# A change to a kernel

A Trainium2 kernel in raw Bass. Each change is traced through the code before it is run; then its result is given, and at the end why.

## The inputs

From the reference program:

~~~python
D_MODEL = 1024
BATCH = 1
SEQ = 512
DEPTH = 2
PLE_DIM = 256
HEAD_DIM = 64
N_Q_HEADS = 16
N_KV_HEADS = 4
Q_PER_KV = N_Q_HEADS // N_KV_HEADS
WINDOW = 128
BLOCK = 128
ROPE_THETA = 10000.0
ATT_Q = N_Q_HEADS * HEAD_DIM
ATT_KV = N_KV_HEADS * HEAD_DIM
RW_HEADS = 16
RW_HEAD = 64
RW_DIM = RW_HEADS * RW_HEAD
DECAY_RANK = 64
ICLR_RANK = 64
GATE_RANK = 160
RW_SHIFT_COLS = 3 * RW_DIM + DECAY_RANK + ICLR_RANK + GATE_RANK
D_IN = ATT_Q + 2 * ATT_KV + RW_SHIFT_COLS + 2 * D_MODEL
FFN_DIM = 2816
CONV_W = 3
NORM_EPS = 1e-6
GN_EPS = 64e-5
POOL_WINDOWS = (2, 4, 8, 16)
N_POOL_GROUPS = len(POOL_WINDOWS)
POOL_GROUP_DIM = D_MODEL // 8
POOL_DIM = N_POOL_GROUPS * POOL_GROUP_DIM
N_HEADS = D_MODEL // 128
QK_NOPE = 64
QK_ROPE = 32
V_DIM = 64
Q_LORA = 384
KV_LORA = 256
ATTN_DIM = N_HEADS * V_DIM
Q_BLOCK = 128
D_FF = 4 * D_MODEL
N_MOD = 6
EPS = 1e-6
IN_SPLITS = (POOL_DIM, Q_LORA, KV_LORA, QK_ROPE, D_MODEL, D_MODEL)
D_IN_2 = sum(IN_SPLITS)
def setup_inputs(seed=0):
    out = dict(first_inputs(seed))
    for name, value in second_inputs(seed + 1).items():
        if name != "x":
            out[name + "_2"] = value
    return out
def setup_inputs(seed=0):
    import zlib
    import numpy as np
    out = dict(_drawn_inputs(seed))
    spreads = {}
    factors = {'att_sinks': 4.512,
     'rw_gn_b': 5.179,
     'conv_b': 4.865,
     'ln1_g_2': 8.0,
     'ln2_g_2': 8.0,
     'b_ada_2': 6.409,
     'q_norm_g_2': 8.0,
     'w_uq_2': 5.505,
     'kv_norm_g_2': 8.0,
     'w_uk_2': 6.332,
     'pool_scale_2': 8.0,
     'final_g_2': 2.828}
    for name, (base, spread) in spreads.items():
        noise = np.random.default_rng([zlib.crc32(name.encode()), seed]).standard_normal(out[name].shape)
        drawn = base * np.exp(spread * noise) if base else spread * noise
        out[name] = __import__('jax').numpy.asarray(drawn.astype(out[name].dtype))
    for name, factor in factors.items():
        out[name] = (out[name] * factor).astype(out[name].dtype)
    return out
~~~

## The kernel

This version passes the check below. Parts that the changes do not touch are left out, as marked.

~~~python
from contextlib import ExitStack
import numpy as np
import concourse.bass as bass
from concourse import mybir
F32 = mybir.dt.float32
F32R = mybir.dt.float32r
I32 = mybir.dt.int32
BF16 = mybir.dt.bfloat16
ACT = mybir.ActivationFunctionType
ALU = mybir.AluOpType
AX = mybir.AxisListType
ADD, SUB, MUL, MAX = ALU.add, ALU.subtract, ALU.mult, ALU.max
P = 128
# ... lines 14 to 17 left out
LAYERS = 2
# ... lines 19 to 21 left out
LEAD = 2
PART = 8
GRING = 12
LOW_PIECES = 4
# ... lines 26 to 30 left out
PAIRS = 8
# ... lines 32 to 71 left out
        self.at = {n: i + 1 for i, n in enumerate(names)}
        self.first = {n: i + 1 for i, n in enumerate(first or names)}
# ... lines 74 to 80 left out
def clear_all(nc, numbers):
    first = 0
    for i, n in enumerate(numbers):
        if i + 1 == len(numbers) or numbers[i + 1] != n + 1:
            nc.multi_engine_barrier(mybir.ALL_ENGINES, sems_to_clear=range(numbers[first], n + 1))
            first = i + 1
# ... lines 87 to 93 left out
    at = WARM.index(name)
# ... lines 95 to 116 left out
def column_sums(pe, b, src, first, end):
    for c in range(BLK):
        for u in range(2):
            last = pe.matmul(b["ps"][half(u), b["norm_bank"], c:c + 1], src[:, c * P + 64 * u:c * P + 64 * u + 64],
                             b["c"]("ones")[:, 0:1], start=first and c == 0, stop=end, skip_group_check=True)
# ... lines 122 to 130 left out
        last = column_sums(pe, b, b["sq"][:, i % 2], False, i == KD - 1)
# ... lines 132 to 137 left out
        last = pe.transpose(b["rstd"][:, c * P:(c + 1) * P], rt[:, c:c + 1].broadcast_to([P, P]), b["c"]("ident"))
# ... lines 139 to 150 left out
def split_matmuls(pe, ps, left, right, n, start=True, stop=True):
    last = None
    for k in range(n):
        for i, (a, c) in enumerate(((0, 0), (0, 1), (1, 0))):
            last = pe.matmul(ps, left[a](k), right[c](k), start=start and k == 0 and i == 0,
                             stop=stop and k == n - 1 and i == 2)
    return last
def tiles_of(high, low):
    return (lambda k: high[:, k]), (lambda k: low[:, k])
def columns_of(unit, n, at=0, width=P, j=0, m=P):
    def part(x):
        w = x[:, at:at + n * width].rearrange("p (k n) -> p k n", k=n)
        return lambda k: w[:, k, j:j + m]
    return part(unit[0]), part(unit[1])
def weight_slot(b, u):
    return (u + b["slot0"]) % SLOTS
def raw_slot(b, u):
    return (u + b["raw0"]) % RAW
class Ring:
    def __init__(self, s, b):
        self.s, self.b, self.u = s, b, 0
    def take(self, pe):
        slot = weight_slot(self.b, self.u)
        self.u += 1
        if self.u > LEAD:
            pe.wait_ge(self.s["w_lo"], self.u - LEAD)
        return self.b["Whi"][:, slot], self.b["Wlo"][:, slot]
class HighParts:
    def __init__(self, s, b, freed):
        self.s, self.b, self.freed, self.u = s, b, freed, LEAD
    def upto(self, act, n):
        while self.u < min(n, len(self.freed) + self.b["leads"]):
            u = self.u
            act.wait_ge(self.s[f"w_in{u % RAW}"], 16 * (u // RAW))
            if u >= SLOTS:
                act.wait_ge(*self.freed[u - SLOTS])
            act.activation(self.b["Whi"][:, weight_slot(self.b, u)], self.b["raw"][:, raw_slot(self.b, u)], ACT.Copy).then_inc(self.s["w_hi"], 1)
# ... lines 188 to 196 stand in the diff
            last = pool.tensor_tensor(b["Wlo"][:, slot, part], b["raw"][:, raw_slot(b, u), part], b["Whi"][:, slot, part].bitcast(F32), SUB)
        last.then_inc(s["w_lo"], 1)
def stream_loads(sp, s, b, first, end, beside=None):
    for u in range(first, end):
        if u >= RAW + LEAD:
            sp.wait_ge(s["w_lo"], u - RAW - LEAD + 1)
        units, total = b["units"], b["units"].shape[0]
        sp.dma_start(b["raw"][:, raw_slot(b, u)], units[u] if u < total else b["next_units"][u - total]) \
# ... lines 205 to 210 stand in the diff
    sp.dma_start(b["ada"][:, m % ADA], ada[layer, m]) \
        .then_inc(s[f"ada_in{m % ADA}"], 16)
def mods_dve(dve, s, b, m):
    g, kp = m // ADA_N, m % ADA_N
    sums, made = b["ps"][:, MOD_BANK], b["macc"][:, g % 2]
# ... lines 216 to 238 left out
def split_act(act, s, name, b, high, n, shift=None, extra=None):
# ... lines 240 to 247 left out
def split_dve(dve, s, name, b, make, high, low, n, shift=None):
    def tile(i):
        if i >= 2:
            dve.wait_ge(s[name + "_lo"], i - 1)
        make(i, b["t2"][:, i % 2]).then_inc(s[name + "_t"], 1)
    tile(0)
    for i in range(n):
# ... lines 255 to 258 left out
        if shift:
            dve.scalar_tensor_tensor(out=low[:, i], in0=b["t2"][:, i % 2], scalar=shift(i), in1=high[:, i].bitcast(F32),
                                     op0=ADD, op1=SUB).then_inc(s[name + "_lo"], 1)
        else:
            dve.tensor_tensor(low[:, i], b["t2"][:, i % 2], high[:, i].bitcast(F32), SUB) \
# ... lines 264 to 267 left out
TURN1 = float(np.float32(6.28125))
TURN2 = float(np.float32(np.float64(TWO_PI - TURN1) // 2.0 ** -21 * 2.0 ** -21))
TURN3 = float(np.float32(TWO_PI - TURN1 - TURN2))
# ... lines 271 to 273 left out
def angle_steps(dve, s, b, name, freq, names):
# ... lines 275 to 277 left out
    for x in names:
        at = ANGLE(0, x)
        if x == "float":
            dve.wait_ge(s[name + "_pos"], 16)
            dve.tensor_copy(ang, pos).then_inc(step, 1)
            continue
# ... lines 284 to 304 left out
GEMM = Steps("r", "k", "w", "a", "g", "v", first=("k", "r", "w", "a", "g", "v"))
EV = Steps("r", "k", "w", "a", "g", "v", first=("k", "r", "w", "a", "g", "v"))
MIX = Steps("dk", "k", "dr", "r", "dv", "v")
PREP_V = Steps("c0", "c1", "c2", "c3", "kkr", "cx", "big", "rn", "kk", "b", "na", "nr", "kf", "ks", "rk",
               first=("kkr", "c0", "c1", "c2", "c3", "cx", "big", "rn", "kk", "b", "kf", "ks", "na", "nr", "rk"))
PREP_G = Steps("bt", "bh", "kt", "kh")
PREP_A = Steps("sqk", "en", "f", "ep", "epx", "rt", first=("sqk", "rt", "en", "f", "ep", "epx"))
# ... lines 312 to 319 left out
INV_A = Steps("d00", "d01", "d10", "d11", *[f"W{l}{h}" for l in range(1, LEVELS) for h in range(2)])
INV_V = Steps("i0", "X00", "i1", "X01", "t00", "T00", "t01", "T01", *[f"{m}{l}{h}" for l in range(1, LEVELS) for h in range(2) for m in "XT"
                              if not (m == "X" and l == LEVELS - 1)])
TAIL_P = Steps("GV", "U0", "U1", "N", "RY", *[f"S{g}" for g in range(1, STEPS)], "Y")
TAIL_A = Steps("GV", "U0", "U1", "S0", "M1", "M0", "YL0", "YL1")
TAIL_V = Steps("S1", "RY0", "S2", "RY1", *[f"S{g}" for g in range(3, STEPS)], "Y")
POST_P = Steps("mean", "var", "rr")
POST_A = Steps("sq", "sd")
POST_V = Steps("d", "rr", "rw", "yn", "ya", "o", "og", "yh", "yl")
RWKV_SEMS = ["lo_hi", "lo_lo", "prep_g", "y_out", "lo_mm", "lo_z", "lo_d", "lo_mix", "lo_act", "gemm_p", "gemm_ev", "mix", "prep_v", "prep_a",
             "ssq_p", "front_p", "front_a", "front_v", "inv_g", "inv_p", "inv_a", "inv_v",
             "tail_p", "tail_a", "tail_v", "post_p", "post_a", "post_v", "bonus_p", "bonus_v"]
T_BANK = (2, 3, 4, 5)
TR_BANK = {"trA": 4, "trB": 5, "trK": 6, "trV": 7}
BANK_U, BANK_S, BANK_RY, BANK_BONUS = 4, 2, 6, 6
M_AT = 4 * CB
G_BANK = {"r": 0, "k": 0, "v": 0, "g": 7, "w": 0, "a": 1}
START_BANK = {("g", 0, "k"): 3, ("g", 0, "g"): 4, ("g", 0, "w"): 5, ("g", 0, "a"): 7, ("g", 0, "r"): 0, ("g", 0, "v"): 1,
              ("ssq", 0): 2, ("rn", 0): 2, ("g", 1, "k"): 1}
FILL = {(PAIRS - 2, "r"): 0, (PAIRS - 2, "k"): 1, (PAIRS - 1, "v"): 2, (PAIRS - 1, "r"): 3, (PAIRS - 1, "k"): 4}
QEARLY = 6
def shared_order():
    order = [("lo", i) for i in range(3)]
# ... lines 343 to 363 left out
    banks, before, last = {}, {}, {}
    for key in order:
        if key[0] == "lo":
# ... lines 367 to 376 left out
        last[bank] = key
    return banks, before
SHARED, BEFORE = shared_order()
def freed_count(s, key):
    if key[0] == "lo":
        return s["lo_z"], key[1] + 1
    if key[0] == "q":
        return s["q_z"], key[1] + 1
    if key[0] == "g":
        return s["gemm_ev"], EV(key[1], key[2])
    if key[0] == "ssq":
        return s["prep_a"], PREP_A(key[1], "rt")
    if key[0] == "rn":
        return s["prep_v"], PREP_V(key[1], "kk")
# ... lines 391 to 404 left out
def half(h):
    return slice(64 * h, 64 * h + 64)
def vhalf(h):
    return slice(64 - 64 * h, 128 - 64 * h)
def block(c):
    return slice(CB * c, CB * c + CB)
def rwkv_gemm_pe(pe, s, b, ring, p, x, part=0, parts=1):
    if part == 0:
# ... lines 413 to 415 left out
    high, low = columns_of(ring.held, KD)
    at = n * part
    last = split_matmuls(pe, rwkv_bank(b, "g", p, x), (lambda k: high(at + k), lambda k: low(at + k)),
                         tiles_of(b["hh"][:, at:at + n], b["hl"][:, at:at + n]), n, start=part == 0, stop=part == parts - 1)
    if part == parts - 1:
        last.then_inc(s["gemm_p"], 1)
def early_query_pe(pe, s, b, ring, i, part=0, parts=1):
    if part == 0:
# ... lines 424 to 426 left out
    high, low = columns_of(ring.held, KD)
    at = n * part
    last = split_matmuls(pe, rwkv_bank(b, "q", i), (lambda k: high(at + k), lambda k: low(at + k)),
                         tiles_of(b["hh"][:, at:at + n], b["hl"][:, at:at + n]), n, start=part == 0, stop=part == parts - 1)
    if part == parts - 1:
# ... lines 432 to 435 left out
def rwkv_lora_pe(pe, s, b, ring, p):
    w = ring.take(pe)
    if p == 0:
        pe.wait_ge(s["lo_lo"], 3)
    banks = [claim(pe, s, b, "g", p, y) for y in "wa"]
    low = (b["loh"], b["lol"])
    for i, (a, c) in enumerate(((0, 0), (0, 1), (1, 0))):
        for h in range(2):
            last = pe.matmul(banks[h], w[a][half(h), h * P:(h + 1) * P], low[c][half(h), 0], start=i == 0, stop=i == 2)
            if i == 2:
                last.then_inc(s["gemm_p"], 1)
# ... lines 447 to 453 stand in the diff
            last = pe.matmul(ps[half(u), 2 * c:2 * c + 2], src[:, c * P + 64 * u:c * P + 64 * u + 64], b["c"]("bd")[:, 0:P:64],
                             start=True, stop=True)
    return last
def head_spread(pe, ps, wide, b):
    for c in range(BLK):
        last = pe.transpose(ps[:, c * P:(c + 1) * P], wide[:, c * P:(c + 1) * P], b["c"]("ident"))
# ... lines 460 to 464 left out
def rwkv_ssq_pe(pe, s, b, p):
    ps = claim(pe, s, b, "ssq", p)
    pe.wait_ge(s["prep_a"], PREP_A(p, "sqk"))
    head_sums(pe, ps, b["sqk"][:], b).then_inc(s["ssq_p"], 1)
def rwkv_rn_pe(pe, s, b, p):
    ps = claim(pe, s, b, "rn", p)
    pe.wait_ge(s["prep_v"], PREP_V(p, "rn"))
    head_spread(pe, ps, b["sqk"], b).then_inc(s["ssq_p"], 1)
def rwkv_turn_pe(pe, s, b, p, x):
    q = p % 2
    src, step = {"trA": (b["ar"][:, q, :, 0], "na"), "trB": (b["bh"], "bh"), "trK": (b["kh"], "kh"), "trV": (b["v"][:, q], "v")}[x]
    if x == "trA":
        pe.wait_ge(s["prep_v"], PREP_V(p, "na"))
        if p == 0:
            pe.wait_ge(s["gemm_ev"], EV(0, "v"))
        if p:
            pe.wait_ge(s["tail_a"], TAIL_A(p - 1, "U1"))
    elif x == "trV":
        pe.wait_ge(s["mix"], MIX(p, "v"))
# ... lines 484 to 486 left out
    else:
        pe.wait_ge(s["prep_g"], PREP_G(p, step))
# ... lines 489 to 493 left out
    ps = b["ps"][:, TR_BANK[x]]
    for c in range(BLK):
        blk = src[:, c] if x == "trA" else src[:, c * P:(c + 1) * P]
        last = pe.transpose(ps[:, c * P:(c + 1) * P], blk, b["c"]("ident"))
    last.then_inc(s["front_p"], 1)
def rwkv_front_pe(pe, s, b, p):
    q = p % 2
    pe.wait_ge(s["prep_v"], PREP_V(p, "nr"))
    if p:
        pe.wait_ge(s["tail_v"], TAIL_V(p - 1, f"S{STEPS - 1}"))
    for m, left in enumerate((b["bt"], b["kt"])):
        pe.wait_ge(s["prep_g"], PREP_G(p, ("bt", "kt")[m]))
# ... lines 506 to 515 left out
def rwkv_inv_pe(pe, s, b, p, amid, between):
    def into(u, bank, c, left, right):
        return pe.matmul(b["ps"][half(u), bank, block(c)], left[:, block(c)], right[:, block(c)], start=True, stop=True)
    for l in range(1, LEVELS):
# ... lines 520 to 548 left out
        for h in range(2):
            pe.wait_ge(s["inv_a"], INV_A(p, f"W{l}{h}"))
            pe.wait_ge(s["inv_v"], INV_V(p, f"T{l - 1}{h}"))
            if l == 1 and h and p + 1 < PAIRS:
                pe.wait_ge(s["gemm_ev"], EV(p + 1, "g"))
# ... lines 554 to 563 left out
def rwkv_tail_pe(pe, s, b, ring, p):
    def ahead(part, parts=8):
# ... lines 566 to 571 left out
    for h in range(2):
        if h == 0:
            pe.wait_ge(s["tail_a"], TAIL_A(p, "GV"))
            pe.wait_ge(s["prep_v"], PREP_V(p, "rk"))
# ... lines 576 to 645 left out
    ps = claim(pe, s, b, "post", p, x)
    if x == "mean":
        pe.wait_ge(s["tail_v"], TAIL_V(p, "Y"))
        last = pe.matmul(ps, b["c"]("bd"), b["y"][:], start=True, stop=True)
    elif x == "var":
        pe.wait_ge(s["post_a"], POST_A(p, "sq"))
        last = head_sums(pe, ps, b["ysq"], b)
    else:
        pe.wait_ge(s["post_v"], POST_V(p, "rw"))
        last = head_spread(pe, ps, b["ysq"], b)
    last.then_inc(s["post_p"], 1)
def unit1(p, x):
    return 3 + 4 * p + ("rkLv" if p else "krLv").index(x)
def rwkv_ev_act(act, s, b, p, names):
    for x in names:
        act.wait_ge(s["gemm_p"], GEMM(p, x))
        if x == "g":
            if p >= 3:
                act.wait_ge(s["post_v"], POST_V(p - 3, "og"))
            act.activation(b["gS"][:, p % 3], rwkv_bank(b, "g", p, "g"), ACT.Copy).then_inc(s["gemm_ev"], 1)
        elif x in "wa":
            dst, bias = {"w": (b["wS"], "w0"), "a": (b["aS"], "a0")}[x]
            if p:
                act.wait_ge(s["prep_v"], PREP_V(p - 1, "kf"))
            act.activation(dst[:], rwkv_bank(b, "g", p, x), ACT.Sigmoid, bias=b["p"](bias, p)).then_inc(s["gemm_ev"], 1)
        else:
            j = "rkv".index(x)
            if p:
                act.wait_ge(s["mix"], MIX(p - 1, x))
            act.activation(b["zp"][:, j, 1:TOK + 1], rwkv_bank(b, "g", p, x), ACT.Copy).then_inc(s["gemm_ev"], 1)
def rwkv_exps_act(act, s, b, p, names):
    ends = b["cum"][:].rearrange("p (g t) -> p g t", t=CB)[:, :, CB - 1]
    for x, dst, src, k in (("en", b["en"][:], b["cum"][:], DECAY), ("f", b["f"][:, p % 2], ends, -DECAY),
                           ("ep", b["cum"][:], b["cum"][:], -DECAY), ("epx", b["cm"][:], b["cm"][:], -DECAY)):
        if x in names:
            act.wait_ge(s["prep_v"], PREP_V(p, "cx" if x in ("ep", "epx") else "c3"))
            if x == "ep":
                act.wait_ge(s["prep_a"], PREP_A(p, "f"))
            act.activation(dst, src, ACT.Exp, scale=k).then_inc(s["prep_a"], 1)
def rwkv_prep_act(act, s, b, p):
    act.wait_ge(s["prep_v"], PREP_V(p, "kkr"))
    if p:
        act.wait_ge(s["ssq_p"], SSQ_P(p - 1, "rn"))
        act.wait_ge(s["prep_g"], PREP_G(p - 1, "kh"))
    act.activation(b["sqk"][:], b["kkr"][:], ACT.Square).then_inc(s["prep_a"], 1)
# ... lines 691 to 694 left out
def rwkv_root_act(act, s, b, p):
    act.wait_ge(s["ssq_p"], SSQ_P(p, "ssq"))
    act.activation(b["rtc"][:], rwkv_bank(b, "ssq", p)[:, 0:2 * BLK], ACT.Sqrt).then_inc(s["prep_a"], 1)
def rwkv_front_act(act, s, b, p, x):
    act.wait_ge(s["front_p"], FRONT_P(p, x))
    ps = b["ps"][:, TR_BANK[x]]
# ... lines 701 to 706 left out
def score_part(b, i, rows=slice(0, P)):
# ... lines 708 to 760 left out
def rwkv_post_act(act, s, b, p):
    act.wait_ge(s["post_v"], POST_V(p, "d"))
    if p:
        act.wait_ge(s["y_out"], 32 * p)
# ... lines 765 to 769 left out
def rwkv_mix_dve(dve, s, b, p, names="rkv"):
    dst = {"r": b["r"][:], "k": b["k"][:], "v": b["v"][:, p % 2]}
    for x in names:
        j = "rkv".index(x)
        step = b["dz"][:, 2 if p == 0 and x == "r" else j]
        dve.wait_ge(s["gemm_ev"], EV(p, x))
        if p and j < 2:
            dve.wait_ge(s["prep_g"], PREP_G(p - 1, ("bt", "kt")[j]))
        if p == 0 and x == "v":
            dve.wait_ge(s["mix"], MIX(0, "r"))
        dve.tensor_tensor(step, b["zp"][:, j, 0:TOK], b["zp"][:, j, 1:TOK + 1], SUB).then_inc(s["mix"], 1)
        dve.wait_ge(s["mix"], MIX(p, "d" + x))
        dve.scalar_tensor_tensor(out=dst[x], in0=step, scalar=b["p"]("mu", 3 + 8 * j + p),
                                 in1=b["zp"][:, j, 1:TOK + 1], op0=MUL, op1=ADD).then_inc(s["mix"], 1)
# ... lines 784 to 787 left out
def rwkv_scan_dve(dve, s, b, p, blocks=range(BLK)):
    if 0 in blocks:
        dve.wait_ge(s["gemm_ev"], EV(p, "w"))
        if p:
            dve.wait_ge(s["prep_a"], PREP_A(p - 1, "epx"))
    for c in blocks:
        dve.tensor_tensor_scan(out=b["cum"][:, c * P:(c + 1) * P], data0=b["c"]("reset"), data1=b["wS"][:, c * P:(c + 1) * P],
                               initial=0.0, op0=MUL, op1=ADD).then_inc(s["prep_v"], 1)
def rwkv_prep1_dve(dve, s, b, p):
    done = lambda x: dve.wait_ge(s["prep_v"], PREP_V(p, x))
    done("c3")
    dve.tensor_tensor(b["cm"][:], b["cum"][:], b["wS"][:], SUB).then_inc(s["prep_v"], 1)
def rwkv_kk_dve(dve, s, b, p):
    dve.wait_ge(s["mix"], MIX(p, "k"))
    dve.tensor_scalar(b["kkr"][:], b["k"][:], b["p"]("kk", p), None, MUL).then_inc(s["prep_v"], 1)
def rwkv_rn_dve(dve, s, b, p):
    done = lambda x: dve.wait_ge(s["prep_v"], PREP_V(p, x))
    dve.wait_ge(s["prep_a"], PREP_A(p, "rt"))
    dve.reciprocal(b["rtc"][:], b["rtc"][:]).then_inc(s["prep_v"], 1)
    done("big")
    dve.tensor_scalar(per_head(b["sqk"][:]), widened(b["rtc"]), 1e12, None, ALU.min).then_inc(s["prep_v"], 1)
def rwkv_prep2_dve(dve, s, b, p):
    done = lambda x: dve.wait_ge(s["prep_v"], PREP_V(p, x))
    dve.wait_ge(s["ssq_p"], SSQ_P(p, "rn"))
    dve.tensor_tensor(b["kkr"][:], b["kkr"][:], rwkv_bank(b, "rn", p), MUL).then_inc(s["prep_v"], 1)
    done("kk")
    dve.wait_ge(s["gemm_ev"], EV(p, "a"))
    dve.tensor_tensor(b["dz"][:, 0], b["kkr"][:], b["aS"][:], MUL).then_inc(s["prep_v"], 1)
def rwkv_turned_dve(dve, s, b, p):
    q = p % 2
    dve.wait_ge(s["prep_v"], PREP_V(p, "kk"))
    dve.wait_ge(s["prep_a"], PREP_A(p, "epx"))
    dve.scalar_tensor_tensor(out=b["ar"][:, q, :, 0], in0=chunks(b["kkr"][:]), scalar=-1.0, in1=chunks(b["cm"][:]),
                             op0=MUL, op1=MUL).then_inc(s["prep_v"], 1)
    dve.wait_ge(s["mix"], MIX(p, "r"))
    dve.tensor_tensor(b["ar"][:, q, :, 1], chunks(b["r"][:]), chunks(b["cum"][:]), MUL).then_inc(s["prep_v"], 1)
def rwkv_prep_pool(pool, s, b, p, names="bk"):
# ... lines 825 to 827 left out
    for x, src, made, t, th in (("b", 0, "b", b["bt"], b["bh"]), ("k", 1, "ks", b["kt"], b["kh"])):
        if x not in names:
            continue
        pool.wait_ge(s["prep_v"], PREP_V(p, made))
        pool.wait_ge(s["prep_a"], PREP_A(p, "f"))
        pool.tensor_tensor(t[:], b["dz"][:, src], b["en"][:], MUL).then_inc(s["prep_g"], 1)
        pool.wait_ge(s["prep_g"], PREP_G(p, x + "t"))
        pool.tensor_tensor(blocks(th[:]), blocks(t[:]), f, MUL).then_inc(s["prep_g"], 1)
def rwkv_prep3_dve(dve, s, b, p):
    done = lambda x: dve.wait_ge(s["prep_v"], PREP_V(p, x))
    dve.tensor_scalar(b["dz"][:, 1], b["aS"][:], -1.0, b["p"]("ka", p), ADD, MUL).then_inc(s["prep_v"], 1)
    done("kf")
    dve.scalar_tensor_tensor(out=b["dz"][:, 1], in0=b["dz"][:, 1], scalar=1.0, in1=b["k"][:], op0=ADD, op1=MUL) \
        .then_inc(s["prep_v"], 1)
def rwkv_prep4_dve(dve, s, b, p):
    dve.wait_ge(s["prep_v"], PREP_V(p, "ks"))
    if p >= 2:
        dve.wait_ge(s["post_v"], POST_V(p - 2, "o"))
    dve.scalar_tensor_tensor(out=b["rk"][:, p % 2], in0=b["r"][:], scalar=b["p"]("rk", p), in1=b["dz"][:, 1], op0=MUL, op1=MUL) \
        .then_inc(s["prep_v"], 1)
# ... lines 848 to 933 left out
def rwkv_out_dve(dve, s, b, p, names):
    done = lambda x: dve.wait_ge(s["post_v"], POST_V(p, x))
    ps = rwkv_bank(b, "post", p, "rr")
# ... lines 937 to 950 left out
    if "yh" in names:
        done("og")
        if p:
            dve.wait_ge(s["y_out"], 32 * p)
        dve.tensor_copy(b["yh"][:], ps).then_inc(s["post_v"], 1)
    if "yl" in names:
        done("yh")
        dve.tensor_tensor(b["yl"][:], ps, b["yh"][:].bitcast(F32), SUB).then_inc(s["post_v"], 1)
def rwkv_store_act(act, s, b, p):
    act.wait_ge(s["post_v"], POST_V(p, "yl"))
    act.dma_start(b["park_yh"][p], b["yh"][:].bitcast(F32)).then_inc(s["y_out"], 16)
    act.dma_start(b["park_yl"][p], b["yl"][:].bitcast(F32)).then_inc(s["y_out"], 16)
def rwkv_pe(pe, s, b, ring):
# ... lines 964 to 966 left out
    split_product(pe, claim(pe, s, b, "lo", 2), w, b).then_inc(s["lo_mm"], 1)
# ... lines 968 to 972 left out
    for part in range(1, 4):
# ... lines 974 to 979 left out
    for p in range(PAIRS):
# ... lines 981 to 986 left out
        def amid(l):
# ... lines 988 to 1013 left out
def rwkv_act(act, s, b, high):
    def low_rank(i):
        act.wait_ge(s["lo_mm"], i + 1)
        act.activation(b["zp"][:, i, 1:TOK + 1], b["ps"][:, i], ACT.Copy).then_inc(s["lo_z"], 1)
    def bent(i, rows, func):
        act.wait_ge(s["lo_mix"], i + 1)
        act.activation(b["lo"][rows, i], b["lo"][rows, i], func).then_inc(s["lo_act"], 1)
    def low_high(i):
        act.wait_ge(s["lo_act"], i + 1)
        act.activation(b["loh"][:, i], b["lo"][:, i], ACT.Copy).then_inc(s["lo_hi"], 1)
    low_rank(0)
    low_rank(1)
    high.upto(act, 5)
    bent(0, slice(0, 64), ACT.Tanh)
    bent(1, slice(0, P), ACT.Sigmoid)
    low_high(0)
    low_high(1)
    low_rank(2)
    high.upto(act, 6)
    bent(2, slice(0, P), ACT.Sigmoid)
# ... lines 1034 to 1041 left out
    high.upto(act, unit1(1, "L") + 1)
    rwkv_ev_act(act, s, b, 1, "r")
    high.upto(act, unit1(1, "v") + 1)
# ... lines 1045 to 1048 left out
    for p in range(PAIRS):
# ... lines 1050 to 1052 left out
        high.upto(act, unit1(p + 2, "k") + 1)
# ... lines 1054 to 1057 left out
        def between(l):
# ... lines 1059 to 1076 left out
            if l == 5:
                high.upto(act, unit1(p + 2, "v" if p + 1 < PAIRS else "L") + 1)
# ... lines 1079 to 1086 left out
def rwkv_dve(dve, s, b):
    def mixed(i):
        dve.wait_ge(s["lo_z"], i + 1)
        dve.tensor_tensor(b["dz"][:, i], b["zp"][:, i, 0:TOK], b["zp"][:, i, 1:TOK + 1], SUB).then_inc(s["lo_d"], 1)
        dve.wait_ge(s["lo_d"], i + 1)
        dve.scalar_tensor_tensor(out=b["lo"][:, i], in0=b["dz"][:, i], scalar=b["p"]("mu", i),
# ... lines 1093 to 1098 stand in the diff
    low(0)
    low(1)
    mixed(2)
    low(2)
    rwkv_mix_dve(dve, s, b, 0, "k")
    rwkv_kk_dve(dve, s, b, 0)
# ... lines 1105 to 1139 left out
                rwkv_bonus_dve(dve, s, b, p)
        rwkv_inv_dve(dve, s, b, p, between)
        rwkv_tail_dve(dve, s, b, p)
    p = PAIRS - 1
    rwkv_mean_dve(dve, s, b, p)
# ... lines 1145 to 1153 stand in the diff
                u = unit1(p + 2, "r" if l == 1 else "k")
                low_parts(pool, s, b, u, u + 1, LOW_PIECES)
            if p + 1 < PAIRS and l == 5:
# ... lines 1157 to 1163 stand in the diff
        b[name] = ctx.enter_context(nc.sbuf_tensor(name, [P, *shape], dt))
    for name in ("v", "rk"):
        sb(name, 2, TOK)
    sb("gS", 3, TOK)
    sb("zp", 3, TOK + 1)
# ... lines 1169 to 1171 left out
    sb("loh", 3, TOK, dt=F32R)
    sb("lol", 3, TOK, dt=F32R)
# ... lines 1174 to 1191 left out
    b["lo"] = b["ar"][:].rearrange("p q c a t -> p (q c a t)").rearrange("p (i t) -> p i t", t=TOK)
# ... lines 1193 to 1199 left out
def attention_pe(pe, s, b, ring):
    h = tiles_of(b["hh"], b["hl"])
# ... lines 1202 to 1206 left out
    for i in range(QEARLY, 10):
# ... lines 1208 to 1212 left out
        split_matmuls(pe, b["ps"][:, i % 4], columns_of(w, KD), h, KD).then_inc(s["qkv_p"], 1)
# ... lines 1214 to 1216 left out
    for u in range(2):
# ... lines 1218 to 1221 left out
        for t in range(BLK):
            left = [lambda k, x=x: x[:, 4 * u + k, t * P:(t + 1) * P] for x in (b["hh"], b["hl"])]
            split_matmuls(pe, b["ps"][:, t, 0:256], left, columns_of(w, 4, width=256, m=256), 4, start=u == 0, stop=u == 1) \
# ... lines 1225 to 1227 left out
    def scores(m, nn):
# ... lines 1229 to 1232 left out
        for n in (2 * nn, 2 * nn + 1):
            lo = 0 if n else P
            for h in range(2):
                last = pe.matmul(b["ps"][:, 2 * nn + h, n % 2 * 256 + lo:n % 2 * 256 + 256],
                                 b["qk"][half(h), m, n * P:(n + 1) * P],
                                 b["qk"][half(h), 8 + m // 4, (n - 1) * P + lo:(n + 1) * P], start=False, stop=True, skip_group_check=True)
# ... lines 1239 to 1275 left out
def attention_act(act, s, b, high):
    for i in range(QEARLY, 10):
# ... lines 1278 to 1282 left out
        if i == QEARLY:
            act.wait_ge(s["y_out"], 32 * PAIRS)
# ... lines 1285 to 1323 left out
def attention_dve(dve, s, b):
# ... lines 1325 to 1351 left out
    def out_low(m):
        dve.wait_ge(s["ao_hi"], m + 1)
        dve.tensor_tensor(b["aol"][:, m], b["ps"][:, 6 + m % 2], b["aoh"][:, m].bitcast(F32), SUB).then_inc(s["ao_lo"], 1)
# ... lines 1355 to 1372 left out
def attention_masks(pool, s, b):
    pool.wait_ge(s["y_out"], 32 * PAIRS)
# ... lines 1375 to 1379 left out
def attention_pool(pool, s, b):
    for m in range(PAIRS):
        pool.wait_ge(s["normp_v"], NORMP_V(m, "rd"))
        for nn in range(2):
            part = b["sm"][:, m % 3, 4 * nn:4 * nn + 4]
# ... lines 1385 to 1389 left out
def gated_pe(pe, s, b, ring, sources):
    for t in range(4):
        for i, (src, ready) in enumerate(sources):
            if t == 0 and ready:
                pe.wait_ge(*ready)
            for j in range(2):
# ... lines 1396 to 1399 left out
                split_matmuls(pe, b["ps"][:, 2 * i + j], columns_of(w, KD), src, KD).then_inc(s["gate_p"], 1)
# ... lines 1401 to 1405 left out
def mixed_low_dve(dve, s, b, first, end):
    for i in range(first, end):
        dve.wait_ge(s["mx_hi"], i + 1)
        dve.tensor_tensor(b["hl"][:, i], b["mixed"][:, i], b["hh"][:, i].bitcast(F32), SUB).then_inc(s["mx_lo"], 1)
def gated_act(act, s, b, high, unit, units, extra=None, amid=None):
# ... lines 1411 to 1442 left out
        last = split_matmuls(pe, ps, columns_of(w, 1, at=k * P), tiles_of(b["hh"][:, k:k + 1], b["hl"][:, k:k + 1]), 1,
                             start=k == 0, stop=k == KD - 1)
# ... lines 1445 to 1448 left out
        for ps, w in zip(banks, units):
# ... lines 1450 to 1466 left out
def copy_act(act, b, mm, copied, dst, high, first, after, n=8, func=ACT.Copy):
# ... lines 1468 to 1486 left out
    order, at = [], []
# ... lines 1488 to 1498 left out
        for q, part in enumerate(parts):
# ... lines 1500 to 1508 left out
def down_pe(pe, s, b, ring, part, m, tiles):
# ... lines 1510 to 1521 left out
    split_matmuls(pe, b["ps"][:, down_bank(i, tiles)], columns_of(w, n), right, n).then_inc(s["dn_p"], 1)
# ... lines 1523 to 1526 left out
    for at, key in enumerate(FFN1[0]):
# ... lines 1528 to 1549 left out
def last_down_pe(pe, s, b, ring, tiles):
# ... lines 1551 to 1554 left out
    for first, end in ((0, early), (early, n)):
        pe.wait_ge(s["g_lo"], g + end)
# ... lines 1557 to 1563 left out
            last = split_matmuls(pe, b["ps"][:, down_bank(i, tiles)], left, right, end - first, start=first == 0, stop=end == n)
            if end == n:
                last.then_inc(s["dn_p"], 1)
def ffn_act(act, s, b, high, first):
# ... lines 1568 to 1575 left out
    for key in FFN1[0]:
        high.around(act, first + FFN1[1][key])
        if key[0] == "up":
            i, j = key[1:]
            slot = 2 * (i % 2) + j
# ... lines 1581 to 1601 left out
    ps = b["ps"][:, down_bank(i, FT)]
# ... lines 1603 to 1606 left out
def ffn_dve(dve, s, b):
# ... lines 1608 to 1612 left out
    def g_low(i):
        dve.wait_ge(s["g_hi"], i + 1)
        dve.tensor_tensor(b["gl"][:, i % GRING], b["ps"][:, 2 * (i % 2)], b["gh"][:, i % GRING].bitcast(F32), SUB).then_inc(s["g_lo"], 1)
    for at, key in enumerate(FFN1[0]):
# ... lines 1617 to 1627 left out
        slot = 2 * (i % 2) + j
        dve.wait_ge(s["up_a"], UP_A(i, ("ca", "cb")[j]))
        dve.scalar_tensor_tensor(out=b["acc"][:, slot, 1:TOK], in0=b["ps"][:, slot, 0:TOK - 1], scalar=b["p"]("cw1", j * FT + i),
                                 in1=b["acc"][:, slot, 1:TOK], op0=MUL, op1=ADD).then_inc(s["up_v"], 1)
        dve.wait_ge(s["up_v"], UP_V(i, "ab"[j] + "1"))
        dve.scalar_tensor_tensor(out=b["acc"][:, slot, 2:TOK], in0=b["ps"][:, slot, 0:TOK - 2], scalar=b["p"]("cw0", j * FT + i),
                                 in1=b["acc"][:, slot, 2:TOK], op0=MUL, op1=ADD).then_inc(s["up_v"], 1)
# ... lines 1635 to 1668 left out
def first_block(nc, b, stream, stream_after, ple, ada, positions):
# ... lines 1670 to 1675 left out
    with ExitStack() as ctx:
# ... lines 1677 to 1717 left out
        for layer in range(LAYERS):
            enter_layer(b, layer, stream[layer], stream[layer + 1] if layer + 1 < LAYERS else stream_after[0])
            with nc.Block() as block:
# ... lines 1721 to 1750 left out
                def _(pool):
# ... lines 1752 to 1762 left out
                    pool.tensor_tensor(b["pl"][:], b["pT"][:], b["ph"][:].bitcast(F32), SUB).then_inc(s["p_lo"], 1)
                    low_parts(pool, s, b, AT_PG, AT_PG + 1)
                    for i in range(KD):
# ... lines 1766 to 1768 left out
                        pool.tensor_tensor(b["hl"][:, i], b["xT"][:, i], b["hh"][:, i].bitcast(F32), SUB).then_inc(s["h3_lo"], 1)
# ... lines 1770 to 1793 left out
                        split_matmuls(pe, b["ps"][:, m % 4], columns_of(w, 2, width=512, j=m % 4 * P), tiles_of(b["ph"], b["pl"]), 2) \
# ... lines 1795 to 1901 left out
def wide_gemm(pe, s, b, i, w, n, width, j):
    right = tiles_of(b["cqh"], b["cql"]) if n == QT else tiles_of(b["ckh"], b["ckl"])
    split_matmuls(pe, b["ps"][:, Q_BANK[i]], columns_of(w, n, width=width, j=j * P), right, n).then_inc(s["q_p"], 1)
def second_pe(pe, s, b):
# ... lines 1906 to 1959 left out
    for t in range(BLK):
        pe.wait_ge(*((s["uq_z"], copied(8 + t)) if t < 2 else (s["uv_z"], t - 1)))
        left = [lambda k, x=x: x[:, k, t * P:(t + 1) * P] for x in (b["ckh"], b["ckl"])]
        split_matmuls(pe, b["ps"][:, 4 + t % 2], left, tiles_of(*right), KVT).then_inc(s["uv_p"], 1)
# ... lines 1964 to 2011 left out
def gated2_pe(pe, s, b, ring):
    for t in range(4):
# ... lines 2014 to 2020 left out
                    split_matmuls(pe, b["ps"][:, 4 + g], columns_of(w, 1, at=g * P), tiles_of(b["poolh"][:, g:g + 1], b["pooll"][:, g:g + 1]), 1) \
# ... lines 2022 to 2026 left out
        for i, src in enumerate((tiles_of(b["yph"], b["ypl"]), tiles_of(b["aoh"], b["aol"]))):
# ... lines 2028 to 2030 left out
            for j in range(2):
                if t:
                    pe.wait_ge(s["gate_v"], MIX_V(t - 1, "ab"[i] + str(j)))
                split_matmuls(pe, b["ps"][:, 4 + 2 * i + j], columns_of(w, 4, width=256, j=j * P), src, 4).then_inc(s["gate_p"], 1)
def second_act(act, s, b, freed):
    high = HighParts(s, b, freed)
# ... lines 2037 to 2069 left out
        ps = b["ps"][:, Q_BANK[i]]
# ... lines 2071 to 2113 left out
    gated_act(act, s, b, high, gate2_unit, 6, amid=pooled)
# ... lines 2115 to 2146 left out
def second_dve(dve, s, b):
# ... lines 2148 to 2194 left out
    def out_low(j):
        dve.wait_ge(s["ao_hi"], j + 1)
        dve.tensor_tensor(b["aol"][:, j], b["ps"][:, 6 + j % 2], b["aoh"][:, j].bitcast(F32), SUB).then_inc(s["ao_lo"], 1)
# ... lines 2198 to 2212 left out
    for g in range(4):
        dve.wait_ge(s["pool_hi"], g + 1)
        dve.tensor_tensor(b["pooll"][:, g], b["u"][:, g, 16:16 + TOK], b["poolh"][:, g].bitcast(F32), SUB).then_inc(s["pool_lo"], 1)
    for g in range(4):
        dve.wait_ge(s["pm_hi"], g + 1)
        dve.scalar_tensor_tensor(out=b["ypl"][:, g], in0=b["ps"][:, 4 + g], scalar=b["p2"]("ps", g), in1=b["yph"][:, g].bitcast(F32),
                                 op0=MUL, op1=SUB).then_inc(s["pm_lo"], 1)
# ... lines 2220 to 2231 left out
    def g_low(i):
        dve.wait_ge(s["g_hi"], i + 1)
        dve.tensor_tensor(b["gl"][:, i % GRING], b["gt"][:, i % 4], b["gh"][:, i % GRING].bitcast(F32), SUB).then_inc(s["g_lo"], 1)
# ... lines 2235 to 2253 left out
def second_pool(pool, s, b):
# ... lines 2255 to 2258 left out
    for h in range(H2):
        pool.wait_ge(*((s["kr_g"], h) if h else (s["w_lo"], AT2_GATE - LEAD)))
# ... lines 2261 to 2264 left out
    for g, w in enumerate(WINDOWS):
# ... lines 2266 to 2279 left out
        pool.tensor_tensor(b["u"][:, g, 16:16 + TOK], src[:, 16:16 + TOK], b["u"][:, g, 16:16 + TOK], SUB).then_inc(s["pool_d"], 1)
# ... lines 2281 to 2292 left out
def second_block(nc, b, stream):
    names = ["tab_in", "zeroed", "n1_sp"] + norms("n2", "nq", "nk", "nx") + HEAD_SEMS
    with ExitStack() as ctx:
# ... lines 2296 to 2336 left out
        for layer in range(LAYERS):
            enter_layer(b, layer, stream[layer], stream[layer + 1] if layer + 1 < LAYERS else None)
            with nc.Block() as block:
                @block.sync
                def _(sp):
                    stream_loads(sp, s, b, LEAD, LEAD + 1)
# ... lines 2343 to 2345 left out
                    stream_loads(sp, s, b, LEAD + 1, UNITS2 + b["leads"])
                @block.gpsimd
                def _(pool):
                    second_pool(pool, s, b)
                    low_parts(pool, s, b, AT2_GATE, UNITS2 + b["leads"])
# ... lines 2351 to 2379 left out
def columns(v, rows=P):
    return np.ascontiguousarray(v.reshape(v.shape[0], -1, rows).transpose(0, 2, 1))
def unit_of(*parts, unit=UNIT):
# ... lines 2383 to 2385 left out
    return np.concatenate(flat + [np.zeros((flat[0].shape[0], P, unit - n), np.float32)], 2)
def ktiles(w, cols=slice(None)):
    w = w[:, :, cols]
    return w.reshape(w.shape[0], -1, P, w.shape[2]).transpose(0, 2, 1, 3)
def rows_up(w, n=P):
    return np.concatenate([w, np.zeros((w.shape[0], n - w.shape[1], w.shape[2]), w.dtype)], 1)
def layout1(a):
    L = LAYERS
    swap = np.arange(D).reshape(8, 2, 64)[:, ::-1].reshape(-1)
    order = [h for j in range(2) for g in range(4) for h in ((2 * j) * 4 + g, (2 * j + 1) * 4 + g)]
    qperm = np.concatenate([np.arange(h * 64, h * 64 + 64) for h in order])
    w = a["w_in"]
    q0, k0, v0, r0, g0 = 0, 1024, 1280, 1536, 1536 + 3360
    rw = r0
    lo0 = rw + 3072
# ... lines 2401 to 2407 stand in the diff
    none = np.zeros((L, 64, P), np.float32)
    for p in range(PAIRS):
# ... lines 2410 to 2416 stand in the diff
    woa = a["w_o_att"][:, qperm]
    wor = a["w_o_rw"][:, swap]
    for t in range(4):
        for m, c in ((w, g0), (w, g0 + 1024), (woa, 0), (wor, 0)):
            units += [tile(m, c + 256 * t), tile(m, c + 256 * t + P)]
    units += [tile(a["w_out"], P * t) for t in range(KD)]
    for key in FFN1[0]:
        if key[0] == "up":
            units.append(tile(a["w_up"], key[2] * FFN + key[1] * P))
        else:
            units.append(tile(a["w_down"], key[2] * P, slice(PART * key[1], PART * key[1] + PART)))
    units += [unit_of(ktiles(a["w_ple"], slice(512 * i, 512 * i + 512))) for i in range(2)]
    units += [tile(a["w_ple_gate"], P * t) for t in range(KD)]
# ... lines 2430 to 2436 stand in the diff
    cw = a["conv_w"]
    cols = {"mix_pre": a["norm_mix_pre"], "mu": mu_all, "w0": a["rw_w0"], "a0": a["rw_a0"], "kk": a["rw_k_k"],
            "ka": a["rw_k_a"], "rk": a["rw_r_k"].reshape(L, D), "gnw": a["rw_gn_w"][:, swap], "gnb": a["rw_gn_b"][:, swap],
            "mix_post": a["norm_mix_post"], "ffn_pre": a["norm_ffn_pre"], "cw0": cw[:, 0], "cw1": cw[:, 1],
            "cw2": cw[:, 2], "cb": a["conv_b"], "ffn_post": a["norm_ffn_post"], "ple": a["norm_ple"]}
    params = np.concatenate([columns(cols[n]) for n in PAR1 if n != "sink"] + [np.broadcast_to(sink, (L, P, 64))], 2)
    ple = a["p"][:, 0].transpose(0, 2, 1).reshape(L, 2, P, TOK).transpose(0, 2, 1, 3)
    return {"stream1": stream, "params1": np.ascontiguousarray(params), "ple": np.ascontiguousarray(ple)}
def layout2(a):
    L = LAYERS
    ada, w = a["w_ada_2"], a["w_in_2"]
    def tile(m, c, k=slice(None)):
        return unit_of(ktiles(m, slice(c, c + P))[:, :, k])
    last = np.zeros((L, P, KD, P), np.float32)
    last[..., NOPE:QK] = ktiles(w, slice(1152, 1184))
    units = [tile(w, 512 + P * i) for i in range(QT + KVT)] + [unit_of(last)] + [tile(w, P * i) for i in range(4)]
    uq = a["w_uq_2"].reshape(L, QT * P, H2, QK)
    rope, nope = uq[..., NOPE:].reshape(L, QT * P, H2 * ROPE), uq[..., :NOPE].reshape(L, QT * P, H2 * NOPE)
    units += [unit_of(ktiles(rope)), unit_of(ktiles(nope, slice(0, 256))), unit_of(ktiles(nope, slice(256, 512)))]
    units += [unit_of(ktiles(a[n].reshape(L, KVT * P, 512))) for n in ("w_uk_2", "w_uv_2")]
    for t in range(4):
# ... lines 2458 to 2460 left out
        units += [tile(w, 2208 + 256 * t + P)] + [unit_of(ktiles(a[n], slice(256 * t, 256 * t + 256))) for n in ("p_pool_2", "p_attn_2")]
    units += [tile(a["w_out_2"], P * t) for t in range(KD)]
    for key in FFN2[0]:
        units.append(tile(a["w_ff1_2"], key[1] * P) if key[0] == "up" else
                     tile(a["w_ff2_2"], key[2] * P, slice(PART * key[1], PART * key[1] + PART)))
    assert len(units) == UNITS2
    mods = [unit_of(ktiles(ada, slice(ADA_W * g, ADA_W * g + ADA_W))[:, :, ADA_K * k:ADA_K * k + ADA_K])
# ... lines 2468 to 2470 left out
    return {"stream2": np.ascontiguousarray(np.stack(units, 1)),
            "ada": np.ascontiguousarray(np.stack(mods, 1)),
            "params2": np.ascontiguousarray(np.concatenate([columns(cols[n]) for n in PAR2], 2)),
            "cond": columns(a["c_2"])[0], "final": columns(a["final_g_2"][None])[0]}
def constants():
    f = np.float32
# ... lines 2477 to 2488 left out
    c["lvl"] = np.concatenate(lv, 1)
    c["reset"] = np.broadcast_to(i[None] % CB != 0, (P, P))
    c["tmask"] = np.concatenate([row < col, row <= col], 1)
# ... lines 2492 to 2494 left out
    c["cmask"] = np.concatenate([np.zeros((P, 384)), np.where(i[:, None] >= i[None], 0.0, NEG)], 1)
    perm1 = np.zeros((P, P))
# ... lines 2497 to 2502 left out
    perm2 = np.zeros((P, P))
# ... lines 2504 to 2515 left out
    return np.ascontiguousarray(np.concatenate([np.asarray(c[n], f) for n in CONST], 1))
EARLY = 259
def prologue(nc, b, x, const, final_gain, cond, positions, units, params, params2):
    with ExitStack() as ctx:
        s, every = semaphores(ctx, nc, ["x_in0", "x_in1", "early_in", "const_in", "gain_in", "c_in", "silu_a", "par_in", "w_in0", "w_in1", "w_hi", "w_lo"] + norms("nx") +
# ... lines 2521 to 2524 left out
        with nc.Block() as block:
            @block.sync
            def _(sp):
# ... lines 2528 to 2530 left out
                for u in range(LEAD):
                    sp.dma_start(b["raw"][:, u], units[u]).then_inc(s[f"w_in{u}"], 16)
# ... lines 2533 to 2545 left out
            def _(act):
# ... lines 2547 to 2553 left out
                for i in range(KD):
                    act.wait_ge(s[f"x_in{i // 4}"], 16 * 4)
                    norm_square_act(act, s, b, "nx", i, b["xT"][:, i])
                    if i in (4, 6):
                        u = i // 2 - 2
                        act.wait_ge(s[f"w_in{u}"], 16)
                        act.activation(b["Whi"][:, u], b["raw"][:, u], ACT.Copy).then_inc(s["w_hi"], 1)
# ... lines 2561 to 2564 left out
            def _(pool):
                for u in range(LEAD):
                    pool.wait_ge(s["w_hi"], u + 1)
                    pool.tensor_tensor(b["Wlo"][:, u], b["raw"][:, u], b["Whi"][:, u].bitcast(F32), SUB).then_inc(s["w_lo"], 1)
# ... lines 2569 to 2592 left out
    b["ps"] = ctx.enter_context(nc.psum_tensor("ps", [P, 8, TOK], F32))
# ... lines 2594 to 2609 left out
    data = {"x": np.ascontiguousarray(a["x"][0].T), "const": constants(), "pos1": a["positions"], "pos2": a["positions_2"],
            **layout1(a), **layout2(a)}
# ... lines 2612 to 2618 left out
~~~

## The check

Each version is built for the chip and then run in the instruction-level simulator with its race detector on. The run must end, and the outputs must be finite and agree with the reference within bounds. A version can fail by a data race, a semaphore race, a deadlock, NaN or inf, wrong values, a read of memory that it has not written, or a refusal by the build. The simulator fills memory that was never written with NaN and refuses most reads of bytes that still belong to an earlier tile.

## Change 1, to the kernel above

~~~diff
--- before.py
+++ after.py
@@ -188,9 +188,18 @@
             self.u += 1
     def around(self, act, u):
         self.upto(act, u + SLOTS)
-def low_parts(pool, s, b, first, end, pieces=1):
+def stacked_low(pool, s, b, u):
+    slot, raw = weight_slot(b, u), raw_slot(b, u)
+    for part in (slice(0, 256), slice(256, 384)):
+        pool.tensor_tensor(b["Wlo"][:, slot, part], b["raw"][:, raw, part], b["Whi"][:, slot, part].bitcast(F32), SUB)
+    high = b["Whi"][REST_LOW, slot, REST]
+    pool.tensor_tensor(high, b["raw"][REST_LOW, raw, REST], high.bitcast(F32), SUB).then_inc(s["w_lo"], 1)
+def low_parts(pool, s, b, first, end, pieces=1, stacked=()):
     for u in range(max(first, LEAD), end):
         pool.wait_ge(s["w_hi"], u - LEAD + 1)
+        if u in stacked:
+            stacked_low(pool, s, b, u)
+            continue
         slot = weight_slot(b, u)
         for i in range(pieces):
             part = slice(i * UNIT // pieces, (i + 1) * UNIT // pieces)
@@ -205,6 +214,9 @@
             .then_inc(s[f"w_in{u % RAW}"], 16)
         if beside:
             beside(u)
+GATE_REST = 32
+REST = slice(3 * P, 4 * P)
+REST_LOW = slice(2 * GATE_REST, 3 * GATE_REST)
 def ada_load(sp, s, b, ada, layer, m):
     if m >= ADA:
         sp.wait_ge(s["md_v"], ADA_K * (m - ADA + 1))
@@ -447,7 +459,9 @@
     ps = claim(pe, s, b, "g", p, "g")
     if p:
         pe.wait_ge(s["front_a"], FRONT_A(p - 1, "trV"))
-    split_matmuls(pe, ps, columns_of(w, 2, at=2 * P), tiles_of(b["loh"][:, 1:3], b["lol"][:, 1:3]), 2).then_inc(s["gemm_p"], 1)
+    split_matmuls(pe, ps, columns_of(w, 1, at=2 * P), tiles_of(b["loh"][:, 1:2], b["lol"][:, 1:2]), 1, stop=False)
+    rows = slice(0, 3 * GATE_REST)
+    pe.matmul(ps, w[0][rows, REST], b["loh"][rows, 2], start=False, stop=True).then_inc(s["gemm_p"], 1)
 def head_sums(pe, ps, src, b):
     for c in range(BLK):
         for u in range(2):
@@ -1093,6 +1107,10 @@
                                  in1=b["zp"][:, i, 1:TOK + 1], op0=MUL, op1=ADD).then_inc(s["lo_mix"], 1)
     def low(i):
         dve.wait_ge(s["lo_hi"], i + 1)
+        if i == 2:
+            amid = slice(GATE_REST, 2 * GATE_REST)
+            dve.tensor_tensor(b["loh"][amid, i], b["lo"][amid, i], b["loh"][amid, i].bitcast(F32), SUB).then_inc(s["lo_lo"], 1)
+            return
         dve.tensor_tensor(b["lol"][:, i], b["lo"][:, i], b["loh"][:, i].bitcast(F32), SUB).then_inc(s["lo_lo"], 1)
     mixed(0)
     mixed(1)
@@ -1145,9 +1163,10 @@
     rwkv_rr_dve(dve, s, b, p)
     rwkv_out_dve(dve, s, b, p, ("yn", "ya", "o", "og", "yh", "yl"))
 def rwkv_pool(pool, s, b):
-    low_parts(pool, s, b, 3, unit1(1, "L"))
+    low_rank = [unit1(p, "L") for p in range(PAIRS)]
+    low_parts(pool, s, b, 3, unit1(1, "L"), stacked=low_rank)
     rwkv_prep_pool(pool, s, b, 0)
-    low_parts(pool, s, b, unit1(1, "L"), unit1(2, "r"))
+    low_parts(pool, s, b, unit1(1, "L"), unit1(2, "r"), stacked=low_rank)
     for p in range(PAIRS):
         def between(l):
             if l in (1, 3):
@@ -1157,7 +1176,7 @@
                 rwkv_prep_pool(pool, s, b, p + 1, "bk")
             if l == 5:
                 u = unit1(p + 2, "L")
-                low_parts(pool, s, b, u, u + 2, LOW_PIECES)
+                low_parts(pool, s, b, u, u + 2, LOW_PIECES, low_rank)
         rwkv_inv_pool(pool, s, b, p, between)
 def rwkv_buffers(ctx, nc, b):
     def sb(name, *shape, dt=F32):
@@ -2401,7 +2420,8 @@
     def tile(m, c, k=slice(None)):
         return unit_of(ktiles(m, slice(c, c + P))[:, :, k])
     last = np.zeros((L, P, KD, P), np.float32)
-    last[..., :32] = ktiles(w, slice(lo0 + 256, lo0 + 288))
+    for g in range(3):
+        last[..., 32 * g:32 * g + 32] = ktiles(w, slice(lo0 + 256, lo0 + 288))
     units = [tile(w, lo0), tile(w, lo0 + P), unit_of(last)]
     wv = w[:, :, rw + 2048:rw + 3072][:, :, swap]
     g2 = a["rw_g2"][:, :, swap]
@@ -2410,7 +2430,7 @@
         c = slice(p * P, p * P + P)
         of = {"r": tile(w, rw + p * P), "k": tile(w, rw + 1024 + p * P),
               "L": unit_of(np.concatenate([a["rw_w2"][:, :, c], none], 1), np.concatenate([none, a["rw_a2"][:, :, c]], 1),
-                           g2[:, :P, c], rows_up(g2[:, P:, c])), "v": tile(wv, p * P)}
+                           g2[:, :P, c], rows_up(np.concatenate([g2[:, P:, c]] * 3, 1))), "v": tile(wv, p * P)}
         units += [of[x] for x in ("rkLv" if p else "krLv")]
     wq = w[:, :, q0:q0 + 1024][:, :, qperm]
     units += [tile(wq, P * i) for i in range(8)] + [tile(w, k0), tile(w, k0 + P), *[unit_of(ktiles(w, slice(v0, v0 + 256))[:, :, k:k + 4]) for k in (0, 4)]]
@@ -2430,7 +2450,7 @@
     assert len(units) == UNITS1
     stream = np.ascontiguousarray(np.stack(units, 1))
     mu = a["rw_mu"]
-    mu_lo = np.concatenate([mu[:, 3072:3360], np.zeros((L, 96), np.float32)], 1)
+    mu_lo = np.concatenate([mu[:, 3072:3360], mu[:, 3328:3360], mu[:, 3328:3360], np.zeros((L, 32), np.float32)], 1)
     mu_all = np.concatenate([mu_lo, mu[:, :2048], mu[:, 2048:3072][:, swap]], 1)
     sink = a["att_sinks"][:, order].reshape(L, 8, 1, 2)
     sink = np.broadcast_to(sink, (L, 8, BLK, 2)).reshape(L, 1, 64)
~~~

### Trace

1. The hunks, in order.
- H1: new `stacked_low` on GpSimd. Two subtractions into `Wlo` columns 0:256 and 256:384, then an in-place subtraction on `Whi[64:96, slot, 384:512]` that increments `w_lo`. `low_parts` gains `stacked`.
- H2: constants. `REST` = 384:512, `REST_LOW` = 64:96.
- H3: the gate product becomes three K=128 matmuls plus one K=96 matmul on `Whi[0:96, REST]` and `loh[0:96, 2]`, which increments `gemm_p`.
- H4: `low(2)` on VectorE writes `loh[32:64, 2]` in place, no longer writes `lol[:, 2]`, and increments `lo_lo`.
- H5, H6: `rwkv_pool` passes `low_rank` as `stacked`.
- H7: `last` holds the 32 gate columns three times, at 0:96.
- H8: the "L" unit holds `g2[:, P:, c]` three times, in rows 0:96.
- H9: `mu_lo` repeats the 32 gate values.

2. Do the host layouts agree? `mu[:, 3072:3360]` has 288 columns, and 288+32+32+32 = 384, the earlier 288+96. Column 2 of "mu" is entries 256:384. Its rows 0:32 are `mu[3328:3360]`, rows 32:96 repeat them, and rows 96:128 are zero. `g2[:, P:, c]` has 160−128 = 32 rows; three copies give 96, and `rows_up` pads 32. The "L" unit has four parts of 128 columns, so the fourth lies at 384:512 = `REST`. Shapes and offsets match.

3. Is the arithmetic the same split product? `mixed(2)`, `bent(2, slice(0, P), ACT.Sigmoid)` and the high copy run over all 128 partitions. After H4, `loh[:, 2]` holds high, low, high in rows 0:32, 32:64, 64:96. After H1, `Whi[:, REST]` holds high, high, low. The contraction gives Whi·xhi + Whi·xlo + Wlo·xhi, the terms `(0, 0), (0, 1), (1, 0)` of `split_matmuls`. Rows 96:128, where the sigmoid gives 0.5, are not read.

4. Which units are stacked? `unit1(0, "L")` = 3+0+2 = 5, `unit1(1, "L")` = 9, `unit1(3, "L")` = 17, `unit1(7, "L")` = 33. The first call covers 3..8 and meets 5. The second covers 9..10, since `unit1(2, "r")` = 11, and meets 9. In the loop at l = 5, p = 0 covers 13, 14 and p = 5 covers 33, 34. For p = 6 and 7 the units are 37, 38 and 41, 42, outside `low_rank`, so they take the plain path. All eight "L" units are stacked.

5. Do the counts hold? Each unit still gives one `w_lo` increment, `low(2)` gives one `lo_lo` increment, and the gate gives one `gemm_p` increment on its last matmul. The Trainium skill, page "TensorE: Matmul & The Clock Gate", states that matmuls end in program order, so that increment covers all four. `lo_lo` ≥ 3 and `GEMM(p, "g")` keep their values, and no wait becomes unreachable.

6. Does anything read bytes no longer written? `Wlo[:, slot, 384:512]` is not rewritten for "L" units. `rwkv_lora_pe` reads columns 0:128 and 128:256, and the gate reads `at=2 * P`, 256:384, so `Wlo` is read only in 0:384. `lol[:, 2]` was read by the removed gate line; the printed readers now take `low[c][half(h), 0]` and `b["lol"][:, 1:2]`. No printed reader touches the unwritten parts.

7. H4's neighbours on VectorE. The instruction waits on `lo_hi` ≥ 3, which follows ScalarE's write of `loh[:, 2]` and, through `lo_act`, the sigmoid on `lo[:, 2]`. Both inputs start at partition 32, one quadrant, so the two-input rule on start partitions is met. The preceding `low(1)` touches index 1 only. TensorE reads `loh[rows, 2]` after `pe.wait_ge(s["lo_lo"], 3)` at p = 0. The destination is `F32R`, like the `lol` destination it replaces, and the input is bitcast to F32. That wait closes the access.

8. H3 in PSUM. `start` is set only at k = 0, i = 0, and all four matmuls write 128 partitions × 512 columns of one bank. The fourth adds where the first set the bits. Its operands start at partition 0 with 96 rows, both `F32R`. It starts in the same row group as its predecessors, so it is not a separate row tile. `w[0]` is ready through `ring.take`: for unit 5, `self.u` becomes 6 and the wait is `w_lo` ≥ 4, the increment of unit 5 (units 2, 3, 4, 5). The lines holding `freed` are left out.

9. H1 in order on GpSimd, for unit 5, after `pool.wait_ge(s["w_hi"], 4)`:
- A reads `raw` and `Whi` in 0:256 and writes `Wlo` 0:256, all 128 partitions.
- B does the same for 256:384.
- C reads `raw[64:96, 384:512]` and `Whi[64:96, 384:512]` and writes the latter.

The three footprints are disjoint in columns, so A, B and C have no hazard among themselves. C's two inputs both start at partition 64. The in-place operands cover identical elements.

10. Does C's increment cover A and B? TensorE reads `Wlo` 0:384 after `w_lo`, and `stream_loads` refills `raw` after `w_lo`. The only increment is on C, which has data on 32 partitions, whereas the earlier `last.then_inc` sat on a 128-partition instruction. The Trainium skill, page "GPSIMD Engine Reference", states that each core serves its own 16 partitions and starts the next instruction when its share is done, so consecutive instructions are no barrier between cores. It also states that an instruction completes only when all eight cores report, and that idle cores still send a dummy request. The TensorE page calls the queue strict FIFO per Q7 core. A core therefore answers for C only after finishing its share of A and B, and C's completion needs all eight. The warning concerns a Pool instruction reading another core's fresh output, and C reads nothing that A or B wrote. The increment covers all three.

11. The new write into `Whi` against ScalarE. ScalarE's copy of unit u precedes C by `w_hi` ≥ u−1. The next copy into that slot, unit u+`SLOTS`, waits on `self.freed[u]`, whose definition is left out. Any TensorE use of unit u follows `w_lo` and so follows C. The gate read this slot of `Whi` before the change as well, with `gemm_p` on its last matmul, so the point of release has not moved.

12. Weighing. Layout, terms, unit indices and counts agree, no space grows, and no printed read lacks a writer. The riskiest new access is C, the in-place GpSimd write into `Whi[64:96]` carrying the only `w_lo` increment. It is closed by `pool.wait_ge(s["w_hi"], u - LEAD + 1)` before it and `pe.wait_ge(self.s["w_lo"], self.u - LEAD)` after it. The residual risks are the race detector's treatment of that narrow increment and the build's handling of a 96-row `F32R` matmul, on which the Trainium skill does not say. The forecast is a pass.

Verdict before the run: it passes the check (chance of passing: 77 in 100).

### Result

The version failed with a data race.

~~~text
RaceCondition: Serialization hazard (Pool instruction with Q7 core 4 reading SBUF partitions 64-79 then Pool instruction with Q7 core 0 reading SBUF partitions 64-79): the earlier instruction is Pool instruction #13 and engine Pool is only synchronized with Pool instructions through #10 when the current instruction issues; two Q7 cores both reading, or both writing, the same 16 SBUF partitions at the same time can corrupt data and hang the Pool engine (seen on trn2 hardware). Make the Pool engine wait for the earlier instruction's completion before it issues the current one.
Earlier instruction:
I-723 :  PL TensorTensor out=[dt.float32r@Wlo_set+2304:[[3072, 128], [1, 128]]] in=[dt.float32@raw_set+1280:[[2048, 128], [1, 128]], dt.float32@Whi_set+2304:[[3072, 128], [1, 128]]] op=AluOpType.subtract 
Current instruction:
I-724 :  PL TensorTensor out=[dt.float32r@Whi_set+199040:[[3072, 32], [1, 128]]] in=[dt.float32@raw_set+132480:[[2048, 32], [1, 128]], dt.float32@Whi_set+199040:[[3072, 32], [1, 128]]] op=AluOpType.subtract  update:S[w_lo]++1
~~~

## Trying a fix

The message pairs two reads by GpSimd, I-723 (#13) and I-724, with Pool synchronized only through #10. I-723 is the second subtraction of `stacked_low`: offset 2304 = 4·512 + 256, 128 partitions, so core 4 reads partitions 64-79. I-724 is the in-place one: 199040 = 64·3072 + 4·512 + 384, 32 partitions. Cores count from the operand's start partition, so core 0 reads 64-79 there. `REST_LOW = slice(2 * GATE_REST, 3 * GATE_REST)` set this off; step 10 took each core's partitions as fixed. The full-width Pool instruction after I-724 meets the same hazard. A repair can be a wait or an explicit drain on both sides, or the same core on the same partitions. Starting at 0 supplies the latter without waits: rows 0:32, 32:64, 64:96 give Wlo·xhi, Whi·xlo, Whi·xhi.

~~~diff
--- before.py
+++ after.py
@@ -217,5 +217,5 @@
 GATE_REST = 32
 REST = slice(3 * P, 4 * P)
-REST_LOW = slice(2 * GATE_REST, 3 * GATE_REST)
+REST_LOW = slice(0, GATE_REST)
 def ada_load(sp, s, b, ada, layer, m):
     if m >= ADA:
~~~

Cores 0 and 1 now serve partitions 0-31 in all three subtractions and in the next full-width one, so no two cores meet on the same partitions. The three host copies of the weights are equal, and `loh` is high in rows 0:32, so the product keeps its terms. Counts and space are unchanged. The remaining risk is a hidden fault: the narrow instruction alone raises `w_lo`, or the 96-row matmul. Both look sound, so a pass is likely. Chance of passing: 88 in 100.

The patched version passed the check.

The pass confirms that starting at partition 0 cures the fault, though the patched version was not run on a chip. It adds no wait and gives up no part of the change; the narrow `w_lo` increment and the 96-row matmul also passed. That the full-width instruction after I-724 meets the same hazard is inferred: the message reports only the pair before it, and the lines that fill `freed`, on which the next `w_hi` wait rests, are left out.

## Why change 1 failed

The rule comes from the message: two Q7 cores may not both read, or both write, the same 16 partitions unordered, whatever the columns. Before the change the back-to-back pieces of `low_parts` all spanned 128 partitions, so each partition kept its core. On trn2 such a meeting has been seen to corrupt data and hang the engine; whether it happens depends on timing, and this version was not run on a chip.

The trace in hindsight. Step 9 went wrong: "The three footprints are disjoint in columns, so A, B and C have no hazard among themselves." It compared bytes only and assumed that two reads cannot conflict. Step 10 built on "each core serves its own 16 partitions" and dismissed the page's warning with "C reads nothing that A or B wrote". That clause is true but does not decide the case.

The code showed the sign: `REST_LOW` = 64:96 gives a Pool instruction a new start partition directly behind a `[:, slot, part]` instruction, with no `pool.wait_ge` between. No step looked at the Pool instruction after C. Step 12 named C as riskiest, but closed it with `w_hi` and `w_lo` waits that do not order B, the Pool instruction directly before it, against it. The indices and counts of steps 2, 4 and 8 recount correctly, and the patched version bears out the narrow `w_lo` increment of step 10. The trace named no second fault.

To carry over. When a change makes a GpSimd compute instruction start at another partition, check whether a different Q7 core then reads partitions that another GpSimd instruction reads, or writes partitions that another one writes. If so, the later of the two must be ordered after the earlier one's completion, or the data moved so that the same core serves those partitions in both. Disjoint columns and read-only overlap do not remove the hazard.
